# A change to a kernel

A Trainium2 kernel in raw Bass. Each change is traced through the code before it is run; then its result is given, and at the end why.

## The inputs

From the reference program:

~~~python
D_MODEL = 1024
BATCH = 1
SEQ = 256
DEPTH = 1
D_MIX = D_MODEL
GLA_HEADS = 4
GLA_HEAD_V = (D_MIX // 2) // GLA_HEADS
GLA_HEAD_K = GLA_HEAD_V // 2
GLA_GATE_RANK = 16
GLA_GATE_TAU = 16.0
GLA_CHUNK = 64
MOBA_HEADS = 4
MOBA_HEAD_DIM = (D_MIX - GLA_HEADS * GLA_HEAD_V) // MOBA_HEADS
MOBA_BLOCK = 256
MOBA_TOPK = 3
MOBA_QUERY_GROUP = 8
ROPE_THETA = 10000.0
D_FF = -(-8 * D_MODEL // (3 * 256)) * 256
EPS = 1e-6
GLA_QK = GLA_HEADS * GLA_HEAD_K
GLA_V = GLA_HEADS * GLA_HEAD_V
MOBA_W = MOBA_HEADS * MOBA_HEAD_DIM
IN_SIZES = (GLA_QK, GLA_QK, GLA_V, GLA_V, GLA_GATE_RANK, MOBA_W, MOBA_W, MOBA_W)
IN_OFFSETS = tuple(int(o) for o in np.cumsum((0,) + IN_SIZES))
D_IN_PROJ = IN_OFFSETS[-1]
kernel_name = "hymba_gla_moba_hybrid_block"
_drawn_inputs = setup_inputs
def setup_inputs(seed: int = 0) -> dict:
    key = jax.random.key(seed)
    ks = jax.random.split(key, 16)
    f32 = jnp.float32
    nrm = lambda k, shape, fan: jax.random.normal(k, shape, f32) * (fan ** -0.5)
    gain = lambda k, shape: 1.0 + 0.02 * jax.random.normal(k, shape, f32)
    x = jax.random.normal(ks[0], (BATCH, SEQ, D_MODEL), f32)
    offsets = jax.random.randint(ks[1], (BATCH, 1), 0, 1024, dtype=jnp.int32)
    positions = (offsets + jnp.arange(SEQ, dtype=jnp.int32)[None, :]).astype(jnp.int32)
    return {
        "x": x,
        "positions": positions,
        "norm1_gain": gain(ks[2], (DEPTH, D_MODEL)),
        "w_in": nrm(ks[3], (DEPTH, D_MODEL, D_IN_PROJ), D_MODEL),
        "w_gate_up": nrm(ks[4], (DEPTH, GLA_GATE_RANK, GLA_QK), GLA_GATE_RANK),
        "b_gate": 0.1 * jax.random.normal(ks[5], (DEPTH, GLA_QK), f32),
        "gla_out_gain": gain(ks[6], (DEPTH, GLA_HEAD_V)),
        "moba_out_gain": gain(ks[7], (DEPTH, MOBA_HEAD_DIM)),
        "w_out": nrm(ks[8], (DEPTH, D_MIX, D_MODEL), D_MIX),
        "norm2_gain": gain(ks[9], (DEPTH, D_MODEL)),
        "w_ffn_gate": nrm(ks[10], (DEPTH, D_MODEL, D_FF), D_MODEL),
        "w_ffn_up": nrm(ks[11], (DEPTH, D_MODEL, D_FF), D_MODEL),
        "w_ffn_down": nrm(ks[12], (DEPTH, D_FF, D_MODEL), D_FF),
        "final_norm_gain": gain(ks[13], (D_MODEL,)),
    }
def setup_inputs(seed=0):
    import zlib
    import numpy as np
    out = dict(_drawn_inputs(seed))
    spreads = {}
    factors = {'b_gate': 3.565,
     'gla_out_gain': 7.518,
     'moba_out_gain': 4.533,
     'norm2_gain': 4.757,
     'final_norm_gain': 2.75}
    for name, (base, spread) in spreads.items():
        noise = np.random.default_rng([zlib.crc32(name.encode()), seed]).standard_normal(out[name].shape)
        drawn = base * np.exp(spread * noise) if base else spread * noise
        out[name] = __import__('jax').numpy.asarray(drawn.astype(out[name].dtype))
    for name, factor in factors.items():
        out[name] = (out[name] * factor).astype(out[name].dtype)
    return out
~~~

## The kernel

This version passes the check below. Parts that the changes do not touch are left out, as marked.

~~~python
from contextlib import ExitStack
import numpy as np
import concourse.bass as bass
from concourse import mybir
P = 128
SEQ, D = 256, 1024
T = SEQ // P
KC = D // P
HEADS = 4
DV = 128
DK = 64
PAIRS = HEADS // 2
# ... lines 13 to 18 left out
D_FF = 2816
# ... lines 20 to 23 left out
FF = 256
PHASES = D_FF // FF
UNIT = 2048
RAW, RING = 3, 6
# ... lines 28 to 30 left out
UNITS = PHASE0 + 3 * PHASES
LOOPED = (PHASES - 3) // 2
# ... lines 33 to 35 left out
SQUARE = 32
QUADS = P // SQUARE
TURNED, MOVED = (0, 1), (2, 3)
# ... lines 39 to 43 left out
ROOT_D = float(D) ** -0.5
# ... lines 45 to 59 left out
def phase_unit(j):
    return PHASE0 + 3 * j - (1 if j else 0)
def fill(u):
    return u // RAW
def build_block(nc, x, positions, norm1_gain, w_in, w_gate_up, b_gate, gla_out_gain, moba_out_gain,
# ... lines 65 to 69 left out
    with ExitStack() as ctx:
        def sb(name, shape, dt=f32):
            return ctx.enter_context(nc.sbuf_tensor(name, [P, *shape], dt))
        def sem(name):
            return ctx.enter_context(nc.semaphore(name))
        acc = ctx.enter_context(nc.psum_tensor("acc", [P, 4, 512], f32))
        aux = ctx.enter_context(nc.psum_tensor("aux", [P, 4, 512], f32))
# ... lines 77 to 79 left out
        x_sb = sb("x_sb", [T, D])
        aT_hi = sb("aT_hi", [KC, SEQ], f32r)
        aT_lo = sb("aT_lo", [KC, SEQ], f32r)
# ... lines 83 to 92 left out
        minus_half = sb("minus_half", [2 * HEADS])
# ... lines 94 to 101 left out
        ms_f = sb("ms_f", [len(X3_PARTS)])
        ms = sb("ms", [3, T])
        rstd = sb("rstd", [3, T])
# ... lines 105 to 119 left out
        reuse_d = sb("reuse_d", [1024])
# ... lines 121 to 124 left out
        low_w = reuse_d[:, 512:512 + KC * SQUARE].rearrange("p (k w n) -> p k w n", k=KC, n=RANK)
# ... lines 126 to 133 left out
        gain_rows = reuse_d[:, 0:P]
# ... lines 135 to 142 left out
        q_mid, k_mid = (reuse_c[:, 512 * i:512 * i + 512].rearrange("p (t n) -> p t n", t=T) for i in range(2))
        q_cum, k_end = (reuse_c[:, 1024 + QK * i:1024 + QK * (i + 1)] for i in range(2))
        gla_rows = reuse_c[:, 0:GLA_TILES * P].rearrange("p (n c i) -> p c n i", c=QUADS, i=SQUARE)
        gla_squares = reuse_f[:, 0:GLA_TILES * P].rearrange("p (c n i) -> p c n i", c=QUADS, i=SQUARE)
        squares = reuse_c[:, 0:1024]
        silu_g = reuse_c[:, 0:512].rearrange("p (t n) -> p t n", t=T)
        hiddenT = reuse_c[:, 1024:1536]
# ... lines 150 to 155 stand in the diff
        m_flat = reuse_d[:, :].rearrange("p (t n) -> p t n", t=T)
        m_rot = reuse_e[:, :].rearrange("p (w t h d) -> p w t h d", w=2, t=T, h=HEADS)
        s_0 = reuse_e[:, 0:512].rearrange("p (h k) -> p h k", h=HEADS)
        s_1 = reuse_e[:, 512:1536].rearrange("p (h k) -> p h k", h=HEADS)
        m_columns = reuse_a[:, :].rearrange("p (c n i) -> p c n i", c=QUADS, i=SQUARE)
        mT_q = reuse_f[:, 0:1024].rearrange("p (t h s) -> p t h s", t=T, h=HEADS)
        mT_k = reuse_f[:, 1024:2048].rearrange("p (h s) -> p h s", h=HEADS)
        m_rows = reuse_e[:, 0:1024].rearrange("p (n c i) -> p c n i", c=QUADS, i=SQUARE)
        m_squares = reuse_c[:, 0:1024].rearrange("p (c n i) -> p c n i", c=QUADS, i=SQUARE)
# ... lines 165 to 167 left out
        x2_squares = reuse_d[:, :].rearrange("p (t c k i) -> p t c k i", t=T, c=QUADS, i=SQUARE)
# ... lines 169 to 209 left out
        rstd_ready = sem("rstd_ready")
# ... lines 211 to 259 left out
        x2_squares_ready = sem("x2_squares_ready")
        x2T_by_act = sem("x2T_by_act")
        x2T_by_dve = sem("x2T_by_dve")
        x2T_in_psum = sem("x2T_in_psum")
        x2T_hi_ready = sem("x2T_hi_ready")
        x2T_lo_ready = sem("x2T_lo_ready")
        gu_in_psum = sem("gu_in_psum")
# ... lines 267 to 273 stand in the diff
        x3_ready = sem("x3_ready")
        x3_sums_ready = sem("x3_sums_ready")
        gained = sem("gained")
        partial_in_psum = sem("partial_in_psum")
        partial_added = sem("partial_added")
        ms_ready = sem("ms_ready")
        out0_left_ready = sem("out0_left_ready")
# ... lines 281 to 283 left out
        m_moves = nc.dram_tensor("m_moves", (P, QUADS, MOBA_TILES * SQUARE), f32).ap()
        block = ctx.enter_context(nc.Block())
        @block.sync
        def _(sp):
# ... lines 288 to 296 left out
            def load_unit(slot, parts, sems=None):
                for (dst, src), loaded in zip(parts, sems or (raw_loaded[slot],) * 2):
                    sp.dma_start(dst, src).then_inc(loaded, 16)
            def rows_unit(slot, w, row, n_rows, col, width, sems=None):
                buf = raw[:, slot, :].rearrange("p (k n) -> p k n", k=n_rows)
                half = n_rows // 2
                load_unit(slot, [(buf[:, h * half:(h + 1) * half, :],
                                  w[row + h * half * P:row + (h + 1) * half * P, col:col + width]
                                  .rearrange("(k p) n -> p k n", p=P)) for h in range(2)], sems)
            def gate_up_unit(slot, j, h):
                buf = raw[:, slot, :].rearrange("p (k w n) -> p k w n", k=4, w=2)
                rows = slice(4 * P * h, 4 * P * (h + 1))
                load_unit(slot, [(buf[:, :, g, :], w[0, rows, bass.ds(j * FF, FF)].rearrange("(k p) n -> p k n", p=P))
                                 for g, w in enumerate((w_ffn_gate, w_ffn_up))])
            def down_unit(slot, j):
                buf = raw[:, slot, :].rearrange("p (k n) -> p k n", k=2)
                load_unit(slot, [(buf[:, k, :], w_ffn_down[0, bass.ds(j * FF + k * P, P), :]) for k in range(2)])
# ... lines 314 to 327 left out
            def columns_back(moved, moves, columns, landed):
                sp.wait_ge(moved, 16)
                for c in range(QUADS):
                    sp.dma_start(columns[SQUARE * c:SQUARE * (c + 1)].rearrange("p g n i -> p g (n i)"),
                                 moves[:, c, :].rearrange("(g j) n -> j g n", g=QUADS)).then_inc(landed, 16)
            in_units(RAW, RAW + 1)
            sp.wait_ge(up_zeroed, 1)
            for n in range(QUADS):
                sp.dma_start(w_up[n * SQUARE:n * SQUARE + RANK, :], w_gate_up[0]).then_inc(up_loaded, 16)
# ... lines 337 to 344 left out
            for n in range(OUT_UNITS):
                u = IN_UNITS + n
                raw_free(u)
                rows_unit(u % RAW, w_out[0], ((n + 2) % 4) * 2 * P, 2, 0, D)
            def ffn_units(j, u, slot, with_down=True):
                for h in range(2):
                    raw_free(u + h)
                    gate_up_unit((slot + h) % RAW, j, h)
                if with_down:
                    raw_free(u + 2)
                    down_unit((slot + 2) % RAW, j - 1)
            ffn_units(0, PHASE0, PHASE0, with_down=False)
            ffn_units(1, phase_unit(1), phase_unit(1))
            sp.wait_ge(x2_ready, 2 * T)
            sp.dma_start(gain_f, final_norm_gain.unsqueeze(0).to_broadcast([P, D])).then_inc(gain_f_loaded, 16)
            with sp.Fori(0, LOOPED) as i:
                for a in range(2):
                    ffn_units(i * 2 + (2 + a), i * 6 + phase_unit(2 + a), phase_unit(2 + a))
            ffn_units(PHASES - 1, phase_unit(PHASES - 1), phase_unit(PHASES - 1))
            raw_free(UNITS - 1)
            down_unit((UNITS - 1) % RAW, PHASES - 1)
            for ready, n, t, (lo, hi) in ((out0_left_ready, 1, 0, (0, 512)), (out0_right_ready, 1, 0, (512, D)),
                                          (out1_by_dve, 1, 1, OUT1_DVE[0]), (out1_by_dve, 2, 1, OUT1_DVE[1])):
                sp.wait_ge(ready, n)
                sp.dma_start(out[0, t * P:(t + 1) * P, lo:hi], out_sb[:, t, lo:hi]).then_inc(out_stored, 16)
            sp.wait_ge(out_stored, 16 * 5)
        @block.gpsimd
        def _(pool):
            n_seq = [0]
            def then(ins):
                n_seq[0] += 1
                ins.then_inc(pool_seq, 1)
                pool.wait_ge(pool_seq, n_seq[0])
            then(nc.gpsimd.memset(ident[:, :], 0.0))
# ... lines 379 to 390 left out
            then(nc.gpsimd.memset(minus_half[:, :], -0.5))
# ... lines 392 to 397 left out
            then(nc.gpsimd.affine_select(out=diagonal, in_=diagonal, compare_op=ALU.is_ge, fill=MASKED, base=0,
# ... lines 399 to 401 left out
            then(nc.gpsimd.memset(before_mid, -1.0 / TAU))
# ... lines 403 to 405 left out
            def wide_rstd(norm, t):
                pool.wait_ge(ss_ready, norm * T + t + 1)
                then(nc.gpsimd.tensor_scalar(ms[:, norm, t:t + 1], ss[:, norm, t:t + 1], 1.0 / D, EPS, ALU.mult, ALU.add))
                nc.gpsimd.tensor_tensor(rstd[:, norm, t:t + 1], ms[:, norm, t:t + 1], minus_half[:, 0:1],
                                        ALU.pow).then_inc(rstd_ready, 1)
            pool.wait_ge(low_loaded, 16)
            pool.wait_ge(gains_ready, 1)
            nc.gpsimd.tensor_tensor(low_w, low_raw[:, :, :].unsqueeze(2).to_broadcast(LOW_COPIES),
                                    gains[:, NORM1_ROW:NORM1_ROW + KC].unsqueeze(2).unsqueeze(3).to_broadcast(LOW_COPIES),
                                    ALU.mult).then_inc(low_w_ready, 1)
# ... lines 416 to 418 left out
            nc.gpsimd.memset(reuse_b[:, :], 0.0).then_inc(a_zeroed, 1)
            for group in range(2):
                pool.wait_ge(ms_h_ready, group + 1)
                nc.gpsimd.tensor_tensor(rstd_h[:, group, :], ms_h[:, group, :], minus_half[:, :],
                                        ALU.pow).then_inc(rstd_h_ready, 1)
            for t in range(T):
                wide_rstd(1, t)
# ... lines 426 to 434 stand in the diff
        def _(pe):
            def product(dst, k, t, right_hi, right_lo, first, last, left_hi=aT_hi, left_lo=aT_lo):
                tok = slice(t * P, (t + 1) * P)
                nc.tensor.matmul(dst, left_hi[:, k, tok], right_hi, start=first, stop=False)
                nc.tensor.matmul(dst, left_hi[:, k, tok], right_lo, start=False, stop=False)
                return nc.tensor.matmul(dst, left_lo[:, k, tok], right_hi, start=False, stop=last)
            def unit_ready(u):
                pe.wait_ge(hi_ready, u - EARLY + 1)
                pe.wait_ge(lo_ready, u - EARLY + 1)
            def weights(slot, width, k, lo=0, hi=None):
                hi = width if hi is None else hi
                return (w_hi[:, slot, k * width + lo:k * width + hi], w_lo[:, slot, k * width + lo:k * width + hi])
# ... lines 447 to 472 left out
            def first_row(k):
                right_hi, right_lo = weights(k // 4, 512, k % 4)
                toks = [slice(t * P, (t + 1) * P) for t in range(T)]
                pe.wait_ge(xT_hi_ready, k + 1)
                pe.wait_ge(first_hi_ready, k) if k else pe.wait_ge(row0_hi_ready, 1)
                for t in range(T):
                    nc.tensor.matmul(acc[:, t, :], aT_hi[:, k, toks[t]], right_hi, start=k == 0, stop=False)
                pe.wait_ge(first_lo_ready, k + 1)
                for t in range(T):
                    nc.tensor.matmul(acc[:, t, :], aT_hi[:, k, toks[t]], right_lo, start=False, stop=False)
                pe.wait_ge(xT_lo_ready, k + 1)
                for t in range(T):
                    last = nc.tensor.matmul(acc[:, t, :], aT_lo[:, k, toks[t]], right_hi, start=False, stop=k == KC - 1)
# ... lines 486 to 489 left out
            def gate_low():
                pe.wait_ge(low_w_ready, 1)
                pe.wait_ge(xT_raw_ready, KC // 2)
                for k in range(KC):
                    group = slice(k % QUADS * SQUARE, (k % QUADS + 1) * SQUARE)
                    last = nc.tensor.matmul(aux[group, 2, 0:SEQ], low_w[:, k, :, :].rearrange("p w n -> p (w n)"),
                                            xT_raw[k // 2][:, k % 2 * SEQ:(k % 2 + 1) * SEQ], start=k < QUADS, stop=k >= QUADS)
# ... lines 497 to 512 left out
            def transposes(bank, blocks):
                for n, src in enumerate(blocks):
                    last = nc.tensor.transpose(aux[:, bank, n * P:(n + 1) * P], src, ident[:, :])
                return last
            def logits():
                pe.wait_ge(lowT_ready, 1)
                pe.wait_ge(up_loaded, 16 * QUADS)
# ... lines 520 to 522 left out
            def cumulate():
# ... lines 524 to 527 left out
                for t, tri in enumerate((tri_rest, tri_cum)):
                    cols, dst = slice(t * QK, (t + 1) * QK), slice((1 - t) * QK, (2 - t) * QK)
# ... lines 530 to 537 left out
            def gla_scores():
                pe.wait_ge(glaT_ready, 1)
                for t in range(T):
                    for pair in range(PAIRS):
                        col = (t * PAIRS + pair) * P
                        for par in range(2):
                            rows = slice(par * DK, (par + 1) * DK)
# ... lines 545 to 576 left out
            def gla_updates():
                pe.wait_ge(block_ready, 10)
                pe.wait_ge(gla_ops_ready, 4)
                for pair in range(PAIRS):
                    for par in range(2):
                        h, rows = 2 * pair + par, slice(par * DK, (par + 1) * DK)
                        cols = slice(h * DV, (h + 1) * DV)
# ... lines 584 to 586 left out
            def gla_outputs():
                pe.wait_ge(a_ready, 2)
                pe.wait_ge(states_ready, 2)
                for t in range(T):
                    for h in range(HEADS):
                        cols = slice(h * DV, (h + 1) * DV)
# ... lines 593 to 604 left out
            def out_product(t, group, n):
                for k in range(4):
                    u = IN_UNITS + 2 * group + k // 2
                    last = product(acc[:, 2 * t + n, :], group * HEADS + k, t,
                                   *weights(u % RING, D, k % 2, 512 * n, 512 * n + 512),
# ... lines 610 to 615 left out
                pe.wait_ge(x2_ready, 2 * t + 2)
                transposes(X2T_BANKS[t], [x_sb[:, t, k * P:(k + 1) * P] for k in range(4, KC)]).then_inc(x2T_in_psum, 1)
            def gate_up(slot, h, t, parity):
                for k in range(4):
                    last = product(aux[:, GATE_UP_BANKS[parity][t], :], 4 * h + k, t, *weights(slot, 512, k),
                                   h == 0 and k == 0, h == 1 and k == 3)
                if t == 1:
# ... lines 623 to 632 stand in the diff
                for k in ks:
                    ins = product(acc[:, 2 * t + n, lo_col - 512 * n:hi_col - 512 * n], k, t,
                                  *weights(slot, D, k, lo_col, hi_col), first and k == 0, (last or stop) and k == 1, *left)
                return ins
            def hiddenT_ready(j):
                pe.wait_ge(hiddenT_hi_ready, j)
                pe.wait_ge(hiddenT_lo_ready, j)
            def down(slot, j, first=False):
                hiddenT_ready(j)
                for t in range(T):
                    for n in range(2):
                        last = down_part(slot, t, 512 * n, 512 * n + 512, first)
                last.then_inc(unit_used, 1)
            def gate_up_phase(u, slot, parity):
                for h in range(2):
                    unit_ready(u + h)
                    for t in range(T):
                        gate_up((slot + h) % RING, h, t, parity)
            def ffn_phase(j, u, slot, parity, first=False):
                gate_up_phase(u, slot, parity)
                unit_ready(u + 2)
                down((slot + 2) % RING, j, first=first)
# ... lines 655 to 688 left out
            ffn_phase(1, phase_unit(1), phase_unit(1), 1, first=True)
            with pe.Fori(0, LOOPED) as i:
                for a in range(2):
                    ffn_phase(i * 2 + (2 + a), i * 6 + phase_unit(2 + a), phase_unit(2 + a), a)
            j, u = PHASES - 1, phase_unit(PHASES - 1)
            gate_up_phase(u, u, j % 2)
            before, final = (u + 2) % RING, (UNITS - 1) % RING
# ... lines 696 to 710 stand in the diff
                    last = product(aux[:, bank, 0:hi - lo], k, t, *weights(final, D, k, lo, hi), k == 0, k == 1, aT_hi, aT_lo)
                last.then_inc(down_in_psum, 1)
        @block.scalar
        def _(act):
            n_seq = [0]
            def then(ins):
                n_seq[0] += 1
                ins.then_inc(act_seq, 1)
                act.wait_ge(act_seq, n_seq[0])
# ... lines 720 to 723 left out
            def split_as(slot, fills, used=None):
                act.wait_ge(raw_loaded[slot % RAW], fills * 32)
                if used is not None:
                    act.wait_ge(unit_used, used)
                nc.scalar.copy(w_hi[:, slot % RING, :], raw[:, slot % RAW, :]).then_inc(hi_ready, 1)
            def split(u):
                split_as(u, fill(u), u - RING + 1 if u >= RING else None)
            def sum_squares(norm, t):
                nc.scalar.activation(reuse_f[:, t * D:(t + 1) * D], x_sb[:, t, :], ACT.Square,
                                     accum_out=ss[:, norm, t:t + 1]).then_inc(ss_ready, 1)
            def take_block(b, dst):
                for t in range(T):
# ... lines 736 to 739 left out
                    act.wait_ge(rstd_ready, t + 1)
                    nc.scalar.activation(dst[:, t], acc[:, 2 * (b % 2) + t, :], ACT.Copy,
                                         scale=rstd[:, 0, t:t + 1]).then_inc(block_ready, 1)
            def take_xT(chunks):
                for k in chunks:
                    act.wait_ge(xT_in_psum, k // 2 + 1)
                    nc.scalar.mul(aT_hi[:, k, :], aux[:, k // 2, (k % 2) * SEQ:(k % 2 + 1) * SEQ],
                                  gains[:, NORM1_ROW + k:NORM1_ROW + k + 1]).then_inc(xT_hi_ready, 1)
            def split_first(n):
                act.wait_ge(first_loaded[n], 16)
                cols = slice((n % 4) * 512, (n % 4 + 1) * 512)
                nc.scalar.copy(w_hi[:, n // 4, cols], raw[:, n // 4, cols]).then_inc(first_hi_ready, 1)
# ... lines 752 to 755 left out
            def copy_xT(pair):
                act.wait_ge(xT_lo_ready, 2 * pair + 2)
                nc.scalar.copy(xT_raw[pair], aux[:, pair, :]).then_inc(xT_raw_ready, 1)
# ... lines 759 to 764 left out
            for h in range(2):
                act.wait_ge(half_loaded[h], 16)
                half = slice(h * UNIT // 2, (h + 1) * UNIT // 2)
                nc.scalar.copy(w_hi[:, EARLY, half], raw[:, EARLY, half]).then_inc((half_hi_ready, hi_ready)[h], 1)
# ... lines 769 to 776 left out
            then(nc.scalar.activation(soft, log_a, ACT.Abs))
            then(nc.scalar.activation(soft, soft, ACT.Exp, scale=-1.0))
# ... lines 779 to 794 left out
            def move_gla(pairs):
                for g, c in pairs:
                    last = nc.scalar.copy(glaT[SQUARE * c:SQUARE * (c + 1), :, SQUARE * g:SQUARE * (g + 1)],
                                          gla_squares[SQUARE * g:SQUARE * (g + 1), c, :, :])
                return last
            moves = [(g, c) for g in range(QUADS) for c in range(QUADS)]
# ... lines 801 to 808 left out
            nc.scalar.copy(mT_k[:, 0:2, :], aux[:, 3, :].rearrange("p (h s) -> p h s", h=2)).then_inc(mT_by_act, 1)
            split(9)
            take_block(3, mv)
            act.wait_ge(m_columns_back, 16 * QUADS)
            nc.scalar.copy(mT_q.rearrange("p t h (g i) -> p (t h) g i", g=QUADS),
# ... lines 814 to 824 left out
            for b in range(2):
                act.wait_ge(probT_in_psum, b + 1)
                nc.scalar.copy(probT[:, b, :, :], aux[:, b, :].rearrange("p (h q) -> p h q", h=HEADS)).then_inc(probT_by_act, 1)
# ... lines 828 to 836 left out
            def take_headsT(group, banks):
# ... lines 838 to 840 left out
                for t, bank in enumerate(banks):
                    act.wait_ge(headsT_in_psum, 2 * group + t + 1)
                    nc.scalar.mul(aT_hi[:, base:base + HEADS, t * P:(t + 1) * P],
                                  aux[:, bank, :].rearrange("p (h q) -> p h q", h=HEADS),
                                  gains[:, row:row + 1]).then_inc(headsT_hi_ready, 1)
            def take_r(t):
                nc.scalar.activation(silu_r[:, t, :, :], acc[:, 2 + t, :].rearrange("p (h v) -> p h v", h=HEADS), ACT.Silu,
                                     scale=rstd[:, 0, t:t + 1]).then_inc(silu_r_ready, 1)
# ... lines 849 to 858 left out
            def move_heads(t, groups):
                act.wait_ge(heads_turned, t + 1)
                for g in groups:
                    for c in range(QUADS):
                        last = nc.scalar.copy(gla_headsT[SQUARE * c:SQUARE * (c + 1), t, :, SQUARE * g:SQUARE * (g + 1)],
                                              head_squares_sb[SQUARE * g:SQUARE * (g + 1), t, c, :, :])
                last.then_inc(heads_by_act, 1)
            def take_gla_headsT(t):
                act.wait_ge(heads_by_act, t + 1)
                nc.scalar.mul(aT_hi[:, HEADS:2 * HEADS, t * P:(t + 1) * P], gla_headsT[:, t, :, :],
# ... lines 869 to 872 left out
            move_heads(1, range(QUADS))
            take_gla_headsT(1)
            def take_x2T(t, k, src):
                nc.scalar.mul(aT_hi[:, k, t * P:(t + 1) * P], src,
# ... lines 877 to 886 left out
            def move_x2_squares(t):
                act.wait_ge(x2_squares_ready, t + 1)
                for g in MOVED:
                    for c in range(QUADS):
                        last = nc.scalar.copy(x2T_left[SQUARE * c:SQUARE * (c + 1), t, :, SQUARE * g:SQUARE * (g + 1)],
                                              x2_squares[SQUARE * g:SQUARE * (g + 1), t, c, :, :])
                last.then_inc(x2T_by_act, 1)
            def take_gate(j, u, parity):
                for t in range(T):
# ... lines 896 to 899 left out
                    if isinstance(j, int):
                        act.wait_ge(rstd_ready, T + t + 1)
                    nc.scalar.activation(silu_g[:, t, :], aux[:, GATE_UP_BANKS[parity][t], 0:FF], ACT.Silu,
                                         scale=rstd[:, 1, t:t + 1]).then_inc(silu_ready, 1)
# ... lines 904 to 915 left out
            def take_hiddenT(dst, src):
                nc.scalar.copy(dst, src.rearrange("p (k s) -> p k s", k=2)).then_inc(hiddenT_hi_ready, 1)
            def ffn_phase(j, u, fills, slot, parity, n_units=3):
                act.wait_ge(hiddenT_built, j)
                act.wait_ge(unit_used, u)
                take_hiddenT(pT_hi[:, :, :], hiddenT)
                for n in range(n_units):
                    split_as(slot + 3 + n, fills, u + (n + 4 - RING))
                take_gate(j, u, parity)
            ffn_phase(1, phase_unit(1), fill(phase_unit(2) + 1), phase_unit(1), 1)
            with act.Fori(0, LOOPED) as i:
                for a in range(2):
                    ffn_phase(i * 2 + (2 + a), i * 6 + phase_unit(2 + a), i * 2 + fill(phase_unit(3 + a) + 1),
                              phase_unit(2 + a), a)
# ... lines 930 to 937 stand in the diff
                nc.scalar.activation(reuse_f[:, t * D + lo:t * D + hi], x_sb[:, t, lo:hi], ACT.Square, scale=ROOT_D,
# ... lines 939 to 954 stand in the diff
            act.wait_ge(out1_right_ready, 1)
            act.dma_start(out[0, P:SEQ, lo:hi], out_sb[:, 1, lo:hi]).then_inc(out_stored, 16)
        @block.vector
        def _(dve):
            n_seq = [0]
            def then(ins):
                n_seq[0] += 1
                ins.then_inc(dve_seq, 1)
                dve.wait_ge(dve_seq, n_seq[0])
            def split(u, slot=None):
                slot = u if slot is None else slot
                dve.wait_ge(hi_ready, u - EARLY + 1)
                nc.vector.tensor_tensor(w_lo[:, slot % RING, :], raw[:, slot % RAW, :],
                                        w_hi[:, slot % RING, :].bitcast(f32), ALU.subtract).then_inc(lo_ready, 1)
            def lo_of_scaled(out_lo, src, gain, hi):
                return nc.vector.scalar_tensor_tensor(out=out_lo, in0=src, scalar=gain, in1=hi.bitcast(f32),
                                                      op0=ALU.mult, op1=ALU.subtract)
            def take_xT(chunks):
                for k in chunks:
                    dve.wait_ge(xT_hi_ready, k // 2 * 2 + 2)
                    lo_of_scaled(aT_lo[:, k, :], aux[:, k // 2, (k % 2) * SEQ:(k % 2 + 1) * SEQ],
                                 gains[:, NORM1_ROW + k:NORM1_ROW + k + 1], aT_hi[:, k, :]).then_inc(xT_lo_ready, 1)
            def split_first(n):
                slot, cols = n // 4, slice((n % 4) * 512, (n % 4 + 1) * 512)
# ... lines 979 to 984 left out
                nc.vector.tensor_tensor(w_lo[:, slot, cols], raw[:, slot, cols], w_hi[:, slot, cols].bitcast(f32),
                                        ALU.subtract).then_inc(first_lo_ready, 1)
# ... lines 987 to 998 left out
            def nearest_turns():
                then(nc.vector.tensor_scalar(turns, ang, 1.0 / (2.0 * np.pi), MAGIC, ALU.mult, ALU.add))
                then(nc.vector.tensor_scalar(turns, turns, -MAGIC, None, ALU.add))
            def take_off(n, part):
                then(nc.vector.scalar_tensor_tensor(out=ang, in0=n, scalar=-part, in1=ang, op0=ALU.mult, op1=ALU.add))
# ... lines 1004 to 1007 left out
            for t in range(T):
                last = nc.vector.tensor_scalar(ang[:, t * HALF:(t + 1) * HALF], freq[:, :], pos_f[:, t:t + 1], None, ALU.mult)
            then(last)
            nearest_turns()
            for h in range(2):
                dve.wait_ge((half_hi_ready, hi_ready)[h], 1)
                half = slice(h * UNIT // 2, (h + 1) * UNIT // 2)
                last = nc.vector.tensor_tensor(w_lo[:, EARLY, half], raw[:, EARLY, half], w_hi[:, EARLY, half].bitcast(f32),
                                               ALU.subtract)
            last.then_inc(lo_ready, 1)
            then(nc.vector.tensor_copy(turns_hi, turns))
            then(nc.vector.tensor_tensor(turns_lo, turns, turns_hi.bitcast(f32), ALU.subtract))
# ... lines 1020 to 1029 left out
            dve.wait_ge(rstd_ready, T)
            dve.wait_ge(bias_loaded, 16)
            for t in range(T):
                last = nc.vector.scalar_tensor_tensor(out=log_a[:, t, :], in0=aux[:, 1, t * QK:(t + 1) * QK],
                                                      scalar=rstd[:, 0, t:t + 1], in1=gate_bias, op0=ALU.mult, op1=ALU.add)
# ... lines 1035 to 1040 left out
            then(nc.vector.scalar_tensor_tensor(out=log_a, in0=log_a, scalar=0.0, in1=soft, op0=ALU.min, op1=ALU.subtract))
            then(nc.vector.tensor_copy(log_hi, reuse_b[:, 512:1024]))
            nc.vector.tensor_tensor(log_lo, reuse_b[:, 512:1024], log_hi.bitcast(f32), ALU.subtract).then_inc(log_a_ready, 1)
# ... lines 1044 to 1047 left out
            then(nc.vector.tensor_scalar(ang, ang, PI_BELOW, -PI_BELOW, ALU.min, ALU.max))
            nc.vector.scalar_tensor_tensor(out=sin_arg, in0=ang, scalar=-1.0, in1=ang, op0=ALU.mult, op1=ALU.max).then_inc(angles_ready, 1)
            def rotate(which):
# ... lines 1051 to 1056 left out
                nc.vector.tensor_tensor(out, both, cos_t[:, :, :].unsqueeze(2).to_broadcast([P, T, 2 * HEADS, HALF]), ALU.mult)
                nc.vector.tensor_tensor(rot_tmp[0], b, sin, ALU.mult).then_inc(turned, 1)
                nc.vector.tensor_tensor(rot_tmp[1], a, sin, ALU.mult).then_inc(turned, 1)
                dve.wait_ge(turned, 2 * which + 1)
                nc.vector.tensor_tensor(out_a, out_a, rot_tmp[0], ALU.subtract)
# ... lines 1062 to 1065 left out
            nc.vector.scalar_tensor_tensor(out=q_mid, in0=gqk[:, :, 0:QK], scalar=float(DK) ** -0.5, in1=q_mid,
                                           op0=ALU.mult, op1=ALU.mult).then_inc(gla_ops_ready, 1)
            nc.vector.tensor_tensor(k_mid, gqk[:, :, QK:2 * QK], k_mid, ALU.mult).then_inc(gla_ops_ready, 1)
            nc.vector.scalar_tensor_tensor(out=q_cum, in0=gqk[:, 1, 0:QK], scalar=float(DK) ** -0.5, in1=q_cum,
                                           op0=ALU.mult, op1=ALU.mult).then_inc(gla_ops_ready, 1)
            nc.vector.tensor_tensor(k_end, gqk[:, 0, QK:2 * QK], k_end, ALU.mult).then_inc(gla_ops_ready, 1)
# ... lines 1072 to 1097 left out
            then(last)
            then(nc.vector.reduce_max(row_max[:, HEADS:2 * HEADS], s_1, AX.X))
            nc.vector.tensor_scalar(neg_max[:, HEADS:2 * HEADS], row_max[:, HEADS:2 * HEADS], -SCALE, None,
                                    ALU.mult).then_inc(max_ready, 1)
            dve.wait_ge(scores_in_psum, 3)
            then(nc.vector.tensor_tensor(s_0, aux[:, 1, :].rearrange("p (h k) -> p h k", h=HEADS),
                                         causal[:, P:2 * P].unsqueeze(1).to_broadcast([P, HEADS, P]), ALU.add))
            then(nc.vector.reduce_max(row_max[:, 0:HEADS], s_0, AX.X))
            nc.vector.tensor_scalar(neg_max[:, 0:HEADS], row_max[:, 0:HEADS], -SCALE, None, ALU.mult).then_inc(max_ready, 1)
# ... lines 1107 to 1113 left out
            def head_squares(group):
                dve.wait_ge(sq_ready, 2 * group + 2)
                then(nc.vector.reduce_sum(ss_h[:, group, :], squares.rearrange("p (c v) -> p c v", v=DV), AX.X))
            def normed(group, t, bank, dst):
                factor = rstd_h[:, group, t * HEADS:(t + 1) * HEADS].unsqueeze(2).to_broadcast([P, HEADS, DV])
                return nc.vector.tensor_tensor(dst, aux[:, bank, :].rearrange("p (h v) -> p h v", h=HEADS), factor, ALU.mult)
            dve.wait_ge(probs_ready, 2)
            then(nc.vector.scalar_tensor_tensor(out=l2_h[:, :], in0=row_sum[:, :], scalar=EPS, in1=row_sum[:, :],
                                                op0=ALU.mult, op1=ALU.mult))
            head_squares(0)
            nc.vector.scalar_tensor_tensor(out=ms_h[:, 0, :], in0=ss_h[:, 0, :], scalar=1.0 / DV, in1=l2_h[:, :],
                                           op0=ALU.mult, op1=ALU.add).then_inc(ms_h_ready, 1)
            dve.wait_ge(update_in_psum, 1)
            for par in range(2):
                rows = slice(par * DK, (par + 1) * DK)
# ... lines 1129 to 1136 left out
            nc.vector.tensor_scalar(ms_h[:, 1, :], ss_h[:, 1, :], 1.0 / DV, EPS, ALU.mult, ALU.add).then_inc(ms_h_ready, 1)
            def take_headsT(group, banks):
# ... lines 1139 to 1141 left out
                for t, bank in enumerate(banks):
                    dve.wait_ge(headsT_hi_ready, 2 * group + t + 1)
                    dst = slice(base, base + HEADS), slice(t * P, (t + 1) * P)
                    lo_of_scaled(aT_lo[:, dst[0], dst[1]], aux[:, bank, :].rearrange("p (h q) -> p h q", h=HEADS),
                                 gains[:, row:row + 1], aT_hi[:, dst[0], dst[1]]).then_inc(headsT_lo_ready, 1)
# ... lines 1147 to 1151 left out
            then(normed(1, 1, 2, o_gla[:, 1, :, :]))
            for t in range(T):
                nc.vector.tensor_tensor(o_gla[:, t, :, :], o_gla[:, t, :, :], silu_r[:, t, :, :], ALU.mult).then_inc(heads_ready, 1)
            for t in range(T):
                dve.wait_ge(heads_ready, T + t + 1)
                nc.vector.transpose(head_squares_sb[:, t], o_gla[:, t, :, :].rearrange("p h (c i) -> p c h i", c=QUADS)
                                    ).then_inc(heads_turned, 1)
            rows = o_gla[:, 0, :, :].rearrange("p h (c i) -> p h c i", c=QUADS)
            for g in (0, 1):
                for c in range(QUADS):
                    last = nc.vector.transpose(gla_headsT[SQUARE * c:SQUARE * (c + 1), 0, :, SQUARE * g:SQUARE * (g + 1)],
                                               rows[SQUARE * g:SQUARE * (g + 1), :, c, :])
            last.then_inc(heads_by_dve, 1)
            def take_gla_headsT(t):
                dve.wait_ge(headsT_hi_ready, T + t + 1)
                dst = slice(HEADS, 2 * HEADS), slice(t * P, (t + 1) * P)
                lo_of_scaled(aT_lo[:, dst[0], dst[1]], gla_headsT[:, t, :, :], gains[:, GLA_ROW:GLA_ROW + 1],
                             aT_hi[:, dst[0], dst[1]]).then_inc(headsT_lo_ready, 1)
            take_gla_headsT(0)
            split(17)
            def residual(t, n, ready):
                cols = slice(512 * n, 512 * n + 512)
                nc.vector.tensor_tensor(x_sb[:, t, cols], acc[:, 2 * t + n, :], x_sb[:, t, cols], ALU.add).then_inc(ready, 1)
            def take_x2T(t, k, src):
                tok = slice(t * P, (t + 1) * P)
                lo_of_scaled(aT_lo[:, k, tok], src, gains[:, NORM2_ROW + k:NORM2_ROW + k + 1],
                             aT_hi[:, k, tok]).then_inc(x2T_lo_ready, 1)
# ... lines 1179 to 1186 left out
            x2_rows = x_sb[:, :, 0:512].rearrange("p t (k c i) -> p t c k i", k=4, c=QUADS)
# ... lines 1188 to 1190 left out
            def turn_x2_left(t, groups):
                for g in groups:
                    for c in range(QUADS):
                        last = nc.vector.transpose(x2T_left[SQUARE * c:SQUARE * (c + 1), t, :, SQUARE * g:SQUARE * (g + 1)],
                                                   x2_rows[SQUARE * g:SQUARE * (g + 1), t, c, :, :])
# ... lines 1196 to 1200 left out
            turn_x2_left(0, TURNED[:1])
            dve.wait_ge(mixed_in_psum, 2)
            residual(0, 1, x2_ready)
            turn_x2_left(0, TURNED[1:]).then_inc(x2T_by_dve, 1)
# ... lines 1205 to 1207 left out
            square_x2_left(1)
            take_x2T_right(0)
            turn_x2_left(1, TURNED).then_inc(x2T_by_dve, 1)
            dve.wait_ge(unit_used, PHASE0)
            residual(1, 1, x2_ready)
            take_x2T_left(1)
            take_x2T_right(1)
# ... lines 1215 to 1222 stand in the diff
                                                   op0=ALU.mult, op1=ALU.mult).then_inc(hidden_ready, 1)
            def build_hiddenT(j):
                dve.wait_ge(hidden_ready, j * 2)
                rows = hidden.rearrange("p t (k c i) -> p t k c i", k=2, c=QUADS)
                cols = hiddenT.rearrange("p (k t g i) -> p t k g i", k=2, t=T, g=QUADS)
                for g in range(QUADS):
                    for c in range(QUADS):
                        last = nc.vector.transpose(cols[SQUARE * c:SQUARE * (c + 1), :, :, g, :],
                                                   rows[SQUARE * g:SQUARE * (g + 1), :, :, c, :])
                last.then_inc(hiddenT_built, 1)
            def take_hiddenT(j, hi, lo, src):
# ... lines 1234 to 1252 stand in the diff
                if n < 3:
                    residual(t, lo // 512, x3_ready)
                else:
                    dve.wait_ge(partial_added, 1)
                    nc.vector.tensor_tensor(x_sb[:, t, lo:hi], aux[:, LAST_BANKS[n - 3], 0:hi - lo], x_sb[:, t, lo:hi],
                                            ALU.add).then_inc(x3_ready, 1)
            def gain_part(n, half=None):
                t, lo, hi = X3_PARTS[n]
                if half is not None:
                    lo, hi = lo + 256 * half, lo + 256 * half + 256
                dve.wait_ge(x3_ready, n + 1)
                nc.vector.tensor_tensor(out_sb[:, t, lo:hi], x_sb[:, t, lo:hi], gain_f[:, lo:hi], ALU.mult).then_inc(gained, 1)
# ... lines 1265 to 1270 stand in the diff
            x3_part(2)
            x3_part(3)
            gain_part(2, 0)
            x3_part(4)
            gain_part(2, 1)
            dve.wait_ge(x3_sums_ready, 4)
            nc.vector.scalar_tensor_tensor(out=ms_f[:, 3:4], in0=ss_f[:, 2:3], scalar=EPS, in1=ss_f[:, 3:4],
# ... lines 1278 to 1284 stand in the diff
                                        ALU.mult).then_inc(out1_by_dve, 1)
_INS = ["x", "positions", "norm1_gain", "w_in", "w_gate_up", "b_gate", "gla_out_gain", "moba_out_gain", "w_out",
        "norm2_gain", "w_ffn_gate", "w_ffn_up", "w_ffn_down", "final_norm_gain"]
def kernel(**inputs):
    import numpy as _np
    import concourse.bacc as _bacc
    from concourse import mybir as _mybir
    from concourse.bass_utils import run_bass_kernel_spmd as _run
# ... lines 1293 to 1297 left out
    out = nc.dram_tensor("out", (1, SEQ, D), _mybir.dt.float32, kind="ExternalOutput").ap()
# ... lines 1299 to 1301 left out
~~~

## The check

Each version is built for the chip and then run in the instruction-level simulator with its race detector on. The run must end, and the outputs must be finite and agree with the reference within bounds. A version can fail by a data race, a semaphore race, a deadlock, NaN or inf, wrong values, a read of memory that it has not written, or a refusal by the build. The simulator fills memory that was never written with NaN and refuses most reads of bytes that still belong to an earlier tile.

## Change 1, to the kernel above

~~~diff
--- before.py
+++ after.py
@@ -150,6 +150,7 @@
         hidden = reuse_c[:, 512:1024].rearrange("p (t n) -> p t n", t=T)
         out_sb = reuse_e[:, :].rearrange("p (t n) -> p t n", t=T)
         gla_headsT = reuse_b[:, :].rearrange("p (t h s) -> p t h s", t=T, h=HEADS)
+        last_squares = reuse_d[:, 0:FF].rearrange("p (c k i) -> p c k i", c=QUADS, i=SQUARE)
         head_squares_sb = reuse_c[:, 0:1024].rearrange("p (t c h i) -> p t c h i", t=T, c=QUADS, i=SQUARE)
         m_raw = reuse_d[:, :].rearrange("p (t h d) -> p t h d", t=T, h=HEADS)
         o_moba = m_raw
@@ -267,7 +268,8 @@
         silu_ready = sem("silu_ready")
         hidden_ready = sem("hidden_ready")
         hiddenT_built = sem("hiddenT_built")
-        hiddenT_in_psum = sem("hiddenT_in_psum")
+        last_squares_ready = sem("last_squares_ready")
+        last_moved = sem("last_moved")
         hiddenT_hi_ready = sem("hiddenT_hi_ready")
         hiddenT_lo_ready = sem("hiddenT_lo_ready")
         down_in_psum = sem("down_in_psum")
@@ -426,9 +428,10 @@
             for n in range(2):
                 pool.wait_ge(x3_sums_ready, n + 1)
                 then(nc.gpsimd.tensor_scalar(ms_f[:, n:n + 1], ss_f[:, n:n + 1], ms_f[:, 0:1] if n else EPS, None, ALU.add))
-            nc.gpsimd.tensor_tensor(rstd[:, 2, 0:1], ms_f[:, 1:2], minus_half[:, 0:1], ALU.pow).then_inc(rstd_ready, 1)
-            pool.wait_ge(rstd_ready, 2 * T + 1)
+            then(nc.gpsimd.tensor_tensor(rstd[:, 2, 0:1], ms_f[:, 1:2], minus_half[:, 0:1], ALU.pow))
             pool.wait_ge(gained, 2)
+            nc.gpsimd.tensor_scalar(out_sb[:, 0, 0:512], out_sb[:, 0, 0:512], rstd[:, 2, 0:1], None,
+                                    ALU.mult).then_inc(out0_left_ready, 1)
             nc.gpsimd.tensor_scalar(out_sb[:, 0, 512:D], out_sb[:, 0, 512:D], rstd[:, 2, 0:1], None,
                                     ALU.mult).then_inc(out0_right_ready, 1)
         @block.tensor
@@ -623,10 +626,6 @@
                     last.then_inc(unit_used, 1)
                 elif h == 1:
                     last.then_inc(gu_in_psum, 1)
-            def last_hidden_transposed():
-                pe.wait_ge(hidden_ready, PHASES * 2)
-                transposes(1, [hidden[:, t, k * P:(k + 1) * P] for k in range(2)
-                               for t in range(T)]).then_inc(hiddenT_in_psum, 1)
             def down_part(slot, t, lo_col, hi_col, first=False, last=False, ks=(0, 1), stop=False):
                 left = (aT_hi, aT_lo) if last else (pT_hi, pT_lo)
                 n = lo_col // 512
@@ -696,15 +695,14 @@
             unit_ready(u + 2)
             hiddenT_ready(j)
             down_part(before, 0, 0, 512)
-            down_part(before, 0, 512, D, ks=(0,))
-            last_hidden_transposed()
-            down_part(before, 0, 512, D, ks=(1,))
+            down_part(before, 0, 512, D)
             down_part(before, 1, 0, 512)
             unit_ready(UNITS - 1)
             hiddenT_ready(PHASES)
             for t, lo, hi in X3_PARTS[:2]:
                 down_part(final, t, lo, hi, last=True).then_inc(down_in_psum, 1)
             down_part(before, 1, 512, D, stop=True).then_inc(partial_in_psum, 1)
+            hiddenT_ready(PHASES + 1)
             down_part(final, *X3_PARTS[2], last=True).then_inc(down_in_psum, 1)
             for bank, (t, lo, hi) in zip(LAST_BANKS, X3_PARTS[3:]):
                 for k in range(2):
@@ -930,8 +928,20 @@
             ffn_phase(PHASES - 1, phase_unit(PHASES - 1), fill(phase_unit(PHASES) + 1), phase_unit(PHASES - 1),
                       (PHASES - 1) % 2, n_units=1)
             nc.scalar.preload_act_table_set("natural_log_exp_and_others")
-            act.wait_ge(hiddenT_in_psum, 1)
-            take_hiddenT(aT_hi[:, 0:2, :], aux[:, 1, :])
+            hiddenT_blocks = hiddenT.rearrange("p (k t g i) -> p t k g i", k=2, t=T, g=QUADS)
+            def take_last_hiddenT(t):
+                act.wait_ge(hiddenT_built, PHASES + t)
+                nc.scalar.copy(aT_hi[:, 0:2, t * P:(t + 1) * P], hiddenT.rearrange("p (k s) -> p k s", k=2)[:, :, t * P:(t + 1) * P]
+                               ).then_inc(hiddenT_hi_ready, 1)
+            take_last_hiddenT(0)
+            act.wait_ge(last_squares_ready, 1)
+            for g in MOVED:
+                for c in range(QUADS):
+                    last = nc.scalar.copy(hiddenT_blocks[SQUARE * c:SQUARE * (c + 1), 1, :, g, :],
+                                          last_squares[SQUARE * g:SQUARE * (g + 1), c, :, :])
+            last.then_inc(last_moved, 1)
+            act.wait_ge(last_moved, 1)
+            take_last_hiddenT(1)
             def x3_squares(n):
                 t, lo, hi = X3_PARTS[n]
                 act.wait_ge(x3_ready, n + 1)
@@ -939,16 +949,13 @@
                                      accum_out=ss_f[:, n:n + 1]).then_inc(x3_sums_ready, 1)
             for n in range(2):
                 x3_squares(n)
-            act.wait_ge(rstd_ready, 2 * T + 1)
-            act.wait_ge(gained, 1)
-            nc.scalar.mul(out_sb[:, 0, 0:512], out_sb[:, 0, 0:512], rstd[:, 2, 0:1]).then_inc(out0_left_ready, 1)
             for n in range(2, 5):
                 x3_squares(n)
             act.wait_ge(x3_sums_ready, 5)
             act.wait_ge(ms_ready, 1)
             then(nc.scalar.activation(ms_f[:, 4:5], ss_f[:, 4:5], ACT.Ln, bias=ms_f[:, 3:4]))
             nc.scalar.activation(rstd[:, 2, 1:2], ms_f[:, 4:5], ACT.Exp, scale=-0.5).then_inc(rstd_ready, 1)
-            act.wait_ge(rstd_ready, 2 * T + 2)
+            act.wait_ge(rstd_ready, 2 * T + 1)
             act.wait_ge(gained, 6)
             lo, hi = OUT1_ACT
             nc.scalar.mul(out_sb[:, 1, lo:hi], out_sb[:, 1, lo:hi], rstd[:, 2, 1:2]).then_inc(out1_right_ready, 1)
@@ -1215,8 +1222,8 @@
             split(18)
             split(19)
             split(20)
-            def take_up(j, parity):
-                for t in range(T):
+            def take_up(j, parity, tiles=range(T)):
+                for t in tiles:
                     dve.wait_ge(silu_ready, j * 2 + (t + 1))
                     nc.vector.scalar_tensor_tensor(out=hidden[:, t, :], in0=aux[:, GATE_UP_BANKS[parity][t], FF:2 * FF],
                                                    scalar=rstd[:, 1, t:t + 1], in1=silu_g[:, t, :],
@@ -1234,19 +1241,38 @@
                 dve.wait_ge(hiddenT_hi_ready, j)
                 nc.vector.tensor_tensor(lo, src.rearrange("p (k s) -> p k s", k=2), hi.bitcast(f32),
                                         ALU.subtract).then_inc(hiddenT_lo_ready, 1)
-            def ffn_phase(j, u, slot, parity, n_units=3):
+            def ffn_phase(j, u, slot, parity, n_units=3, tiles=range(T)):
                 build_hiddenT(j)
                 take_hiddenT(j, pT_hi[:, :, :], pT_lo[:, :, :], hiddenT)
                 for n in range(n_units):
                     split(u + 3 + n, slot + 3 + n)
-                take_up(j, parity)
+                take_up(j, parity, tiles)
             take_up(0, 0)
             ffn_phase(1, phase_unit(1), phase_unit(1), 1)
             with dve.Fori(0, LOOPED) as i:
                 for a in range(2):
                     ffn_phase(i * 2 + (2 + a), i * 6 + phase_unit(2 + a), phase_unit(2 + a), a)
-            ffn_phase(PHASES - 1, phase_unit(PHASES - 1), phase_unit(PHASES - 1), (PHASES - 1) % 2, n_units=1)
-            take_hiddenT(PHASES, aT_hi[:, 0:2, :], aT_lo[:, 0:2, :], aux[:, 1, :])
+            ffn_phase(PHASES - 1, phase_unit(PHASES - 1), phase_unit(PHASES - 1), (PHASES - 1) % 2, n_units=1, tiles=(0,))
+            hidden_blocks = hidden.rearrange("p t (k c i) -> p t c k i", k=2, c=QUADS)
+            hiddenT_blocks = hiddenT.rearrange("p (k t g i) -> p t k g i", k=2, t=T, g=QUADS)
+            def turn_last_hidden(t, groups):
+                for g in groups:
+                    for c in range(QUADS):
+                        last = nc.vector.transpose(hiddenT_blocks[SQUARE * c:SQUARE * (c + 1), t, :, g, :],
+                                                   hidden_blocks[SQUARE * g:SQUARE * (g + 1), t, c, :, :])
+                last.then_inc(hiddenT_built, 1)
+            def take_last_hiddenT(t):
+                tok = slice(t * P, (t + 1) * P)
+                dve.wait_ge(hiddenT_hi_ready, PHASES + t)
+                nc.vector.tensor_tensor(aT_lo[:, 0:2, tok], hiddenT.rearrange("p (k s) -> p k s", k=2)[:, :, tok],
+                                        aT_hi[:, 0:2, tok].bitcast(f32), ALU.subtract).then_inc(hiddenT_lo_ready, 1)
+            dve.wait_ge(hidden_ready, PHASES * 2 - 1)
+            turn_last_hidden(0, range(QUADS))
+            take_up(PHASES - 1, (PHASES - 1) % 2, (1,))
+            dve.wait_ge(hidden_ready, PHASES * 2)
+            nc.vector.transpose(last_squares, hidden_blocks[:, 1]).then_inc(last_squares_ready, 1)
+            take_last_hiddenT(0)
+            turn_last_hidden(1, TURNED)
             def x3_part(n):
                 t, lo, hi = X3_PARTS[n]
                 dve.wait_ge(down_in_psum, n + 1)
@@ -1265,6 +1291,8 @@
             dve.wait_ge(gain_f_loaded, 16)
             for n in range(2):
                 x3_part(n)
+                if n == 0:
+                    take_last_hiddenT(1)
                 gain_part(n)
             dve.wait_ge(partial_in_psum, 1)
             residual(1, 1, partial_added)
@@ -1278,7 +1306,7 @@
                                            op0=ALU.add, op1=ALU.add).then_inc(ms_ready, 1)
             for n in range(3, 5):
                 gain_part(n)
-            dve.wait_ge(rstd_ready, 2 * T + 2)
+            dve.wait_ge(rstd_ready, 2 * T + 1)
             dve.wait_ge(gained, 5)
             for lo, hi in OUT1_DVE:
                 nc.vector.tensor_scalar(out_sb[:, 1, lo:hi], out_sb[:, 1, lo:hi], rstd[:, 2, 1:2], None,
~~~

### Trace

1. The diff, hunk by hunk.
 - `last_squares`: new view of `reuse_d[:, 0:256]`, shape (c=4, k=2, i=32).
 - Semaphores: `hiddenT_in_psum` goes; `last_squares_ready` and `last_moved` arrive.
 - Pool: `rstd[:, 2, 0:1]` is awaited through `then` and no longer raises `rstd_ready`. Pool also scales the left half of `out_sb` tile 0.
 - PE: the last PE transposes into aux bank 1 are removed, and `hiddenT_ready(PHASES + 1)` is added before `X3_PARTS[2]`.
 - ACT: two per-tile copies of `hiddenT` into `aT_hi`, moves of groups 2 and 3, the left scaling removed, and the final `rstd_ready` threshold lowered to 2T+1.
 - DVE: `take_up` is split by tile, with per-tile turns, `last_squares`, and per-tile `aT_lo`. The second `aT_lo` follows `x3_part(0)`, and the `rstd_ready` threshold is 2T+1.

2. Is `reuse_d` free at the end? Printed users are `low_w`, `gain_rows`, `m_flat`, `m_raw` and `x2_squares`, all earlier stages. ACT reads `x2_squares` in `move_x2_squares` ahead of its FFN phases. DVE writes `last_squares` after `silu_ready` reaches 22, raised by ACT after those copies in its FIFO. The `gain_f` allocation is not printed. Could it be `reuse_d`? Its DMA waits only for `x2_ready` 4, and ACT's `move_x2_squares(1)` read is not ordered before that by any printed line. Sharing would already expose the passing code to a race, so nothing printed shows an overlap.

3. Do the blocks land correctly? `hidden_blocks[:, 1]` is (p, c, k, i) with columns k*128+32c+i. A DVE transpose works on 32×32 blocks, as the Trainium skill's VectorE page states, so `last_squares[32g+a, c, k, b]` equals `hidden[32g+b, 1, k*128+32c+a]`. ACT copies `last_squares[32g:, c]` to `hiddenT_blocks[32c:, 1, :, g, :]`. Partition 32c+a, chunk k, token 32g+b receives that value, which is the full transpose. The sliced shapes are both (32, 2, 32). Tile 1 has g=0,1 by DVE and g=2,3 by ACT; tile 0 has all four by DVE. Every byte is covered.

4. Counts, with PHASES = 11. `hidden_ready` is 20 after phase 9 and 21 after tile 0 of phase 10. DVE waits for `PHASES * 2 - 1` = 21, turns tile 0, then `take_up` for tile 1 waits for `silu_ready` 22 and raises `hidden_ready` to 22. The next wait is 22, so both transposes of tile 1 see finished data.
 `hiddenT_built`: phases 1 to 10 give 10, `turn_last_hidden(0)` gives 11, and `turn_last_hidden(1, TURNED)` gives 12. ACT waits for 11 and 12. `hiddenT_hi_ready` and `hiddenT_lo_ready` run 10, 11, 12 the same way. PE asks for 11 before the two tile 0 parts and 12 before the first tile 1 part with `last=True`. These agree.

5. Is old `hiddenT` overwritten while being read? In phase 10, DVE's `take_hiddenT` waits for `hiddenT_hi_ready` 10, so ACT's read is complete. DVE's own read precedes its `hidden_ready` 21 wait, reached by a later DVE instruction on a strict FIFO engine. ACT's moves into tile 1 wait for `last_squares_ready`, later still. During them DVE reads only tile 0 columns in `take_last_hiddenT(0)` and writes groups 0 and 1 of tile 1. The column sets are disjoint: for k=0, tile 0 is 0:128, DVE writes 128:192 and ACT 192:256.

6. Does ACT read its own moved groups too early? `last.then_inc(last_moved, 1)` and `act.wait_ge(last_moved, 1)` separate them; the eight copies complete in FIFO order. Groups 0 and 1 are behind `hiddenT_built` 12. DVE's second read waits for `hiddenT_hi_ready` 12, which follows both. The Trainium skill warns that DRAIN does not protect same-engine read-after-write, but a semaphore stands on each such edge here.

7. The removed `hiddenT_in_psum` wait also sat between PE's reads of `aT_hi` chunks 0 and 1 and their overwrite. What replaces it? Those chunks are read by `gate_up` h=0, both tiles. PE then issues h=1, tile 0, which raises `gu_in_psum`, and matmuls complete in order. `take_up` for tile 0 needs `silu_ready` 21, produced from that gate bank. The wait inside `take_gate` is on an omitted line, but it guards the same unchanged PSUM read. ACT's copy into `aT_hi` follows `hiddenT_built` 11, hence that silu. The h=0 reads are over. `aT_lo` is written later still. `down_part(before, ...)` reads `pT_hi` and `pT_lo`, which are untouched.

8. PSUM banks: removing the bank 1 transposes only removes accesses. The final products into `LAST_BANKS` come after `hiddenT_ready(12)`, which follows both `take_up` reads of aux. PE's tile 0 parts use acc banks 0 and 1 in turn; `x3_part(0)` waits for `down_in_psum` 1 and reads bank 0 while bank 1 is being written. `residual(1, 1, partial_added)` reads bank 3 after `partial_in_psum`, with PE on bank 2 or aux.

9. Can the new waits form a cycle? DVE waits in `x3_part(0)` for `down_in_psum` 1. PE needs `hiddenT_ready(11)`, given by `take_last_hiddenT(0)` before it, and unit UNITS-1 = u+3, split by `n_units=1` in phase 10. PE then stops at 12, which needs ACT's second copy (before `x3_squares(0)`) and DVE's second subtraction immediately after `x3_part(0)`. ACT needs `last_squares` and built 12, both issued by DVE before `x3_part(0)`. No edge returns.

10. The `rstd_ready` total: Pool gives 2T = 4, and ACT's Exp gives 5. ACT and DVE wait for 5. ACT had waited for `T + t + 1` = 4 in its first gate phase, so its increment is ordered after Pool's and 5 can only mean the Exp. No printed wait for 2T+2 remains. `rstd[:, 2, 0:1]` is now read only by Pool, after `then`.

11. Pool scaling: `gained` 2 comes after `gain_part(0)` and `gain_part(1)`, both tile 0 halves. Pool touches SBUF only, and the pointer form is the one already used on the right half. SP stores after `out0_left_ready` 1. ACT's removed `gained` 1 and `rstd_ready` waits guarded only the removed multiply; its later `x3_squares` keep `x3_ready`. ACT's final read waits for `gained` 6, matching 1+1+2+2. `out_stored` still reaches 80 from four SP stores and one ACT store.

12. Forecast: no fault follows from the printed lines. The riskiest new access is DVE's read of tile 1 of `hiddenT`, filled by two engines. `dve.wait_ge(hiddenT_hi_ready, PHASES + t)` closes it, behind ACT's `last_moved` and `hiddenT_built` waits. Remaining doubt lies in the omitted allocation of `gain_f` and the omitted gate waits. A pass is expected.

Verdict before the run: it passes the check (chance of passing: 88 in 100).

### Result

The version passed the check.

## Why change 1 passed

A near version failed with a semaphore race:

~~~text
SemaphoreRace: Activation (I-1793) increments semaphore 151:rstd_ready from 5 to 6 and is not ordered after Pool (I-308)'s wait for it >= 5, which can be met by Pool (I-306) (incremented it to 5) and also by this update: on hardware the wait may pass after either.
~~~

From that version to this one:

~~~diff
--- before.py
+++ after.py
@@ -429,6 +429,5 @@
                 pool.wait_ge(x3_sums_ready, n + 1)
                 then(nc.gpsimd.tensor_scalar(ms_f[:, n:n + 1], ss_f[:, n:n + 1], ms_f[:, 0:1] if n else EPS, None, ALU.add))
-            nc.gpsimd.tensor_tensor(rstd[:, 2, 0:1], ms_f[:, 1:2], minus_half[:, 0:1], ALU.pow).then_inc(rstd_ready, 1)
-            pool.wait_ge(rstd_ready, 2 * T + 1)
+            then(nc.gpsimd.tensor_tensor(rstd[:, 2, 0:1], ms_f[:, 1:2], minus_half[:, 0:1], ALU.pow))
             pool.wait_ge(gained, 2)
             nc.gpsimd.tensor_scalar(out_sb[:, 0, 0:512], out_sb[:, 0, 0:512], rstd[:, 2, 0:1], None,
@@ -957,5 +956,5 @@
             then(nc.scalar.activation(ms_f[:, 4:5], ss_f[:, 4:5], ACT.Ln, bias=ms_f[:, 3:4]))
             nc.scalar.activation(rstd[:, 2, 1:2], ms_f[:, 4:5], ACT.Exp, scale=-0.5).then_inc(rstd_ready, 1)
-            act.wait_ge(rstd_ready, 2 * T + 2)
+            act.wait_ge(rstd_ready, 2 * T + 1)
             act.wait_ge(gained, 6)
             lo, hi = OUT1_ACT
@@ -1308,5 +1307,5 @@
             for n in range(3, 5):
                 gain_part(n)
-            dve.wait_ge(rstd_ready, 2 * T + 2)
+            dve.wait_ge(rstd_ready, 2 * T + 1)
             dve.wait_ge(gained, 5)
             for lo, hi in OUT1_DVE:
~~~

The easiest place to break was the `rstd_ready` count. The kernel before the change had Pool raise it to 5 and wait for `2 * T + 1`, and ACT's Exp raise it to 6. That was safe because ACT first ran its own `act.wait_ge(rstd_ready, 2 * T + 1)` before the left multiply, so Exp's increment came after Pool's.

The near version moved that multiply to Pool and lost ACT's wait. Exp needs only `x3_sums_ready` and `ms_ready`, and no printed chain leads from Pool's `ALU.pow` to either of those. So Pool's wait for 5 could be met by Pool's own increment or by ACT's, exactly as the message says of I-306 and I-1793. The deciding rule follows from the message and from the kernel that passed before: an increment that could also meet a wait must be ordered after that wait, or, as ACT's wait did, after the increment that the wait is meant for.

This version signals the pow through `then`, on `pool_seq`, which the printed lines show only Pool raising. `rstd_ready` then gets 2T = 4 from Pool and the fifth from Exp. ACT's earlier wait for `T + t + 1` = 4 orders Exp's increment after Pool's four, so the two final waits for `2 * T + 1` = 5 mean Exp alone.

On a chip the near version's early wait was not run. The pow and the multiply both start at partition 0, so each Q7 core would read its own result; whether harm follows is unclear.

The trace in hindsight. The forecast was right. Step 10 decided it: Pool gives 4, Exp gives the fifth, and Pool's pow is awaited through `then`.

Step 11 is false where it says the removed waits "guarded only the removed multiply". The removed `act.wait_ge(rstd_ready, 2 * T + 1)` also put Exp's increment to 6 after Pool's increment to 5; the near version shows what its loss does while Pool still waits on `rstd_ready`.

Steps 2 and 7 rested on left-out lines, the allocation of `gain_f` and the wait inside `take_gate`; steps 8 and 11 took bank and tile places from `X3_PARTS`, whose values are not printed. The pass settles these doubts for the simulator only.

To carry over. When a multiply and its waits move from one engine to another, check whether a removed wait also ordered a later increment of the same semaphore by the old engine, and recount who can meet each remaining wait.
